# A change to a kernel

A Trainium2 kernel in raw Bass. Each change is traced through the code before it is run; then its result is given, and at the end why.

## The inputs

From the reference program:

~~~python
D_MODEL = 1024
BATCH = 1
SEQ = 256
DEPTH = 2
A_HEADS = 4
A_DK = 128
A_DV = 128
CONV_K = 4
B_HEADS = 4
B_DK = 128
B_DV = 128
CHUNK = 64
C_HEADS = 16
C_KV_HEADS = 4
C_GROUP = C_HEADS // C_KV_HEADS
C_HD = 64
WINDOW = 128
ROPE_THETA = 10000.0
D_FF = 4 * D_MODEL
PLE_DIM = 256
EPS = 1e-6
N_EVEN = (DEPTH + 1) // 2
N_ODD = DEPTH // 2
A_QK = A_HEADS * A_DK
A_V = A_HEADS * A_DV
B_QK = B_HEADS * B_DK
B_V = B_HEADS * B_DV
A_CONV_CH = 2 * A_QK + A_V
A_COLS = 2 * A_QK + A_V + 2 * A_HEADS + A_V
B_COLS = 2 * B_QK + B_V + 2 * B_HEADS + B_V
IN_COLS = A_COLS + B_COLS
MIX_AB = A_V + B_V
C_Q = C_HEADS * C_HD
C_KV = C_KV_HEADS * C_HD
C_COLS = C_Q + 2 * C_KV
F32 = jnp.float32
MEM_LEN = 256
N_HEADS_GROUP = 4
HEAD_DIM = 64
GROUP_WIDTH = N_HEADS_GROUP * HEAD_DIM
N_GROUPS = 5
MIX_WIDTH = N_GROUPS * GROUP_WIDTH
MLA_Q_RANK = 192
MLA_KV_RANK = 128
MLA_NOPE_DIM = 64
MLA_ROPE_DIM = 32
MLA_QK_DIM = MLA_NOPE_DIM + MLA_ROPE_DIM
DIFF_QK_DIM = HEAD_DIM // 2
MOBA_TOPK = 3
def setup_inputs(seed=0):
    out = dict(first_inputs(seed))
    for name, value in second_inputs(seed + 1).items():
        if name != "x":
            out[name + "_2"] = value
    return out
def setup_inputs(seed=0):
    import zlib
    import numpy as np
    out = dict(_drawn_inputs(seed))
    spreads = {}
    factors = {'i_bias_b': 64.0,
     'attn_norm_2': 3.189,
     'mem_norm_2': 8.0,
     'mla_cq_norm_2': 8.0,
     'mla_ckv_norm_2': 8.0,
     'mla_q_norm_2': 8.0,
     'mla_k_norm_2': 8.0,
     'fox_q_norm_2': 8.0,
     'fox_k_norm_2': 8.0,
     'moba_q_norm_2': 8.0,
     'moba_k_norm_2': 8.0,
     'diff_lambda_2': 5.048,
     'diff_q_norm_2': 8.0,
     'diff_k_norm_2': 8.0,
     'diff_sub_norm_2': 6.961,
     'mem_q_norm_2': 8.0,
     'mem_k_norm_2': 8.0,
     'ffn_conv_b_2': 8.0}
    for name, (base, spread) in spreads.items():
        noise = np.random.default_rng([zlib.crc32(name.encode()), seed]).standard_normal(out[name].shape)
        drawn = base * np.exp(spread * noise) if base else spread * noise
        out[name] = jnp.asarray(drawn.astype(out[name].dtype))
    for name, factor in factors.items():
        out[name] = (out[name] * factor).astype(out[name].dtype)
    return out
~~~

## The kernel

This version passes the check below. Parts that the changes do not touch are left out, as marked.

~~~python
import itertools
from collections import namedtuple
from contextlib import ExitStack
import numpy as np
import concourse.bass as bass
import concourse.mybir as mybir
F32 = mybir.dt.float32
I32 = mybir.dt.int32
F32R = mybir.dt.float32r
ACT = mybir.ActivationFunctionType
ALU = mybir.AluOpType
AXX = mybir.AxisListType.X
P = 128
SEQ = 256
NT = SEQ // P
D = 1024
DC = D // P
EPS = 1e-6
# ... lines 19 to 28 left out
DFF1 = 4096
DFF2 = 2816
# ... lines 31 to 40 left out
COLS = {}
# ... lines 42 to 44 left out
    COLS[_name] = _at
# ... lines 46 to 111 left out
        self.n, self.keys = 0, {}
    def __call__(self, *keys):
        self.n += self.step
        for key in keys:
# ... lines 116 to 118 left out
    def at(self, key):
        return self.sem, (self.step if self.counted is None else self.counted[key])
    def last(self):
        return self.sem, self.n
# ... lines 123 to 134 left out
class Banks:
    def __init__(self, psum, evacuated, engine):
        self.psum, self.evacuated, self.engine = psum, evacuated, engine
        self.filled, self.of, self.turn, self.held = [0] * 8, {}, 0, [False] * 8
    def fill(self, key, hold=False):
        while self.held[self.turn]:
            self.turn = (self.turn + 1) % 8
        b = self.turn
        self.turn = (b + 1) % 8
        if self.filled[b]:
            self.engine.wait_ge(self.evacuated[b], self.filled[b])
        assert key not in self.of, key
        self.filled[b] += 1
        self.of[key], self.held[b] = (b, self.filled[b]), hold
        return self.psum[b]
    def let_go(self, key):
        self.held[self.of[key][0]] = False
    def __getitem__(self, key):
        return self.psum[self.of[key][0]]
    def read(self, key):
        return self.evacuated[self.of[key][0]], 1
    def was_read(self, key):
        b, n = self.of[key]
        return self.evacuated[b], n
class Weights:
    def __init__(self, plan, raw, high, low, width):
        self.plan, self.raw, self.high, self.low, self.width = plan, raw, high, low, width
        self.n_raw, self.n_half = raw.shape[1] // width, high.shape[1] // (width // 2)
        self.parts = [(j, part) for j, p in enumerate(plan) for part in p["parts"]]
        self.first_part, n = [], 0
# ... lines 165 to 174 left out
    def halves(self, n):
        j, part = self.parts[n]
        a, b = part(self.raw_slot(j)).shape[1:]
        at = (n % self.n_half) * (self.width // 2)
        return [x[:, at:at + a * b].rearrange("p (k n) -> p k n", k=a) for x in (self.high, self.low)]
    def take(self, key):
        j = self.used
        assert self.plan[j]["key"] == key, (self.plan[j]["key"], key)
        self.used += 1
        return j
    def first(self, key, times=0):
        found = [self.first_part[j] for j, p in enumerate(self.plan) if p["key"] == key]
        return found[times]
def panel(key, w, k0, kc, n0, nn, by_columns=False):
    def view(slot):
        return slot.rearrange("p (k n) -> p k n", k=kc)
    def pieces(slot):
        return [(view(slot), w[k0 * P:(k0 + kc) * P, n0:n0 + nn].rearrange("(k p) n -> p k n", p=P))]
    if by_columns:
        parts = [lambda slot, i=i: view(slot)[:, :, i * nn // 2:(i + 1) * nn // 2] for i in range(2)]
    else:
        parts = [lambda slot, i=i: view(slot)[:, i * kc // 2:(i + 1) * kc // 2, :] for i in range(2)]
    return dict(key=key + (k0, n0), pieces=pieces, size=kc * nn, parts=parts)
def by_features(key, w, n0, n1):
    return [panel(key, w, 0, DC, n, 256, True) for n in range(n0, n1, 256)]
def by_tokens(key, w, n0, n1):
    return [panel(key, w, k, 4, n, min(512, n1 - n)) for n in range(n0, n1, 512) for k in (0, 4)]
def deep(key, w, chunks):
# ... lines 203 to 208 stand in the diff
        v = slot.rearrange("p (k n) -> p k n", k=DC)
        return [(v[:, :, i * 8:i * 8 + 8], w[:, c:c + 8].rearrange("(k p) n -> p k n", p=P))
                for i, c in enumerate((COL_BETA, COL_IF))]
    gates = [dict(key=("gates",), pieces=gate_pieces, size=DC * 16, parts=[lambda slot: slot.rearrange("p (k n) -> p k n", k=DC)])]
    plan = []
    for i, (key, n0) in enumerate(FEATURES_AB):
# ... lines 215 to 217 left out
    plan += deep(("out_ab",), T["w_out_ab"][0], OUT_AB)
    for layer in range(2):
        if layer:
            plan += sum([by_tokens(("qkv_c",), T["w_qkv_c"][0], n, n + 512) for n in (1024, 0, 512)], [])
# ... lines 222 to 228 stand in the diff
        def mla_pieces(slot, uq=uq, ukv=ukv):
            return [(slot[:, 0:384], uq[0:P, :]), (slot[0:64, 384:768], uq[P:192, :]), (slot[:, 768:1280], ukv)]
        plan += by_tokens(("in_2", l), T["w_in_2"][l], 0, 2048)
        plan.append(dict(key=("mla", l), pieces=mla_pieces, size=1280, parts=[]))
        plan += by_tokens(("in_2", l), T["w_in_2"][l], 2048, D_IN2)
        plan += deep(("o_2", l), T["w_o_2"][l], OUT_2)
# ... lines 235 to 241 stand in the diff
    shape.insert(axis, n)
    return ap.unsqueeze(axis).to_broadcast(shape)
def skewed(stages, n):
    for step in range(n + max(lag for lag, _ in stages)):
# ... lines 246 to 248 left out
def half(pair, index):
    return tuple(v[index] for v in pair)
# ... lines 251 to 256 left out
def shaped(v, *shape):
    names = "abcd"[:len(shape)]
    return v if len(shape) == 1 else v.rearrange("p (%s) -> p %s" % (" ".join(names), " ".join(names)),
                                                 **{k: n for k, n in zip(names, shape)})
def allocate(k, ctx):
    nc, scopes, n_cut = k.nc, {"left": [], "right": []}, [0]
    def sbuf(name, shape, dt=F32):
        return ctx.enter_context(nc.sbuf_tensor(name, shape, dt))
    def cut(name, *shape, dt=F32, side="left"):
        n_cut[0] += 1
        n = int(np.prod(shape))
        return shaped(scopes[side][-1].enter_context(nc.sbuf_tensor(f"{name}{n_cut[0]}", [P, n], dt, side=side))[:, :], *shape)
    def right(name, *shape, dt=F32):
        return cut(name, *shape, dt=dt, side="right")
    def pair(name, *shape, side="left"):
        return cut(name + "_high", *shape, dt=F32R, side=side), cut(name + "_low", *shape, dt=F32R, side=side)
# ... lines 273 to 276 left out
    k.consts, k.cols, k.rows = sbuf("consts", [P, N_KEPT]), sbuf("cols", [P, N_COLS]), sbuf("rows", [P, ROW_MAX])
    k.h, k.trig_table = sbuf("h", [P, DC, SEQ]), sbuf("trig", [P, 2, NT, 60])
    k.hT = sbuf("hT_high", [P, DC, SEQ], F32R), sbuf("hT_low", [P, DC, SEQ], F32R)
# ... lines 280 to 312 left out
    m.u, m.post_inv = shaped(m.both_gates, DC, SEQ), cut("post_inv", NT)
    close()
    k.ff1, k.ple, k.ff2, k.mix2 = [None, None], [None, None], [None, None], [None, None]
    for layer in range(2):
        if layer:
# ... lines 318 to 329 left out
            m.QK, m.k2, m.mx, m.den = [cut("QK", 3, SEQ) for _ in range(2)], cut("k2", 2, NT, P), cut("mx", 2, NT, 4), cut("den", 2, 4, 4)
            m.minus_sink = cut("minus_sink", CH)
            close()
# ... lines 333 to 342 stand in the diff
            close("right")
        close()
        scope()
        m = k.ple[layer] = Memory()
        m.hT, m.gate, m.emb = pair("gate_hT", DC, SEQ), cut("gate", 4, 512), cut("emb", 4, 512)
# ... lines 348 to 351 left out
        m.mixed = cut("mixed", 2, NT, 256)
        scope()
        m.hp, m.PT, m.squares, m.st, m.st2 = cut("hp", NT, D_IN2), cut("PT", 4, 4, P), [cut("squares", 1024), k.junk], cut("st", NT, 48), cut("st2", NT, 24)
# ... lines 355 to 357 left out
        m.hT, m.inv = k.hT, cut("inv", NT)
        m.fx, m.lf, m.gb, m.lm, m.fc, m.X = cut("fx", NT, 4), cut("lf", NT, 4), cut("gb", 4, NT, P), cut("lm", 68), cut("fc", NT, 4), cut("X", 4, 384)
        close("right")
        m.S = cut("S", 2, 4, 512)
# ... lines 362 to 371 left out
        m.hT, m.aT, m.pad, m.cv = k.hT, pair("aT", DFF2 // P, SEQ), cut("pad", 2, 2, SEQ + 2), cut("cv", 3, 2, SEQ)
# ... lines 373 to 381 left out
    k.eps, k.ident, k.ones, k.tri = const("eps"), const("ident"), const("causal3")[:, P:2 * P], const("causal3")
def tensor_product(k, out, x, w, first, last):
    (xh, xl), (wh, wl) = x, w
    k.E.matmul(out, xh, wh, start=first, stop=False)
    k.E.matmul(out, xh, wl, start=False, stop=False)
    return k.E.matmul(out, xl, wh, start=False, stop=last)
def tensor_transposes(k, key, blocks):
    bank = k.banks.fill(key)
    for i, src in enumerate(blocks):
        mm = k.E.transpose(bank[0:src.shape[-1], i * P:(i + 1) * P], src, k.ident)
    mm.then_inc(*k.s.products(key))
def tensor_feature_major(k, st, src, n):
    for c in range(0, n, 2):
        tensor_transposes(k, (st, "T", c), [src[:, t, (c + i) * P:(c + i + 1) * P] for i in range(2) for t in range(NT)])
def tensor_along_tokens(k, st, inv):
    bank = k.banks.fill((st, "factor"))
    k.E.wait_ge(*k.s.factored.at(st))
    for t in range(NT):
        mm = k.E.matmul(bank[:, t * P:(t + 1) * P], inv[:, t:t + 1].to_broadcast([P, P]), k.ident, start=True, stop=True)
    mm.then_inc(*k.s.products((st, "factor")))
def chunk_ready(k, st, c):
    key = ("mem" if st[0] == "mem" else st, "T", c - c % 2)
    return k.banks.was_read(key) if key in k.banks.of else k.s.residual_low.at((st, c // 2))
# ... lines 405 to 418 left out
    banks = [k.banks.fill((st, c)) for key, c in two]
    for ds in ((0,), (1,), (2, 3), (4, 5), (6, 7)):
        k.E.wait_ge(*(chunk_ready(k, st, ds[0]) if ds[0] else k.s.residual_low.at((st, "first"))))
        for n, bank, (key, c) in zip(ns, banks, two):
# ... lines 423 to 432 left out
def tensor_token_linear(k, st, key, xT, n0, nn, between=None):
    for _ in tensor_token_parts(k, st, key, xT, n0, nn):
        if between is not None:
            next(between, None)
def tensor_token_parts(k, st, key, xT, n0, nn, halved=False):
    banks = [k.banks.fill((st, n0, t), hold=True) for t in range(NT)]
    for k0 in (0, 4):
        n = k.w.first_part[k.w.take(key + (k0, n0))]
        for i in range(2):
# ... lines 442 to 447 left out
            for t in range(NT):
# ... lines 449 to 451 left out
                keys = ([("half", n + i)] if t else []) + ([(st, n0, t)] if last else [])
# ... lines 453 to 462 left out
def tensor_deep_panel(k, st, held, x, c0, key, ready, first, last, between=iter(())):
    n = k.w.first_part[k.w.take(key)]
    k.E.wait_ge(*ready)
    for b, i in [(b, i) for b in range(DC) for i in range(2)] if last else [(b, i) for i in range(2) for b in range(DC)]:
# ... lines 467 to 469 left out
        mm = tensor_product(k, held[b // 2][:, b % 2 * SEQ:(b % 2 + 1) * SEQ], half(w, np.s_[:, 0, b * P:(b + 1) * P]),
                            half(x, np.s_[:, c0 + i, :]), first and i == 0 and b % 2 == 0, last and i == 1 and b % 2 == 1)
        keys = [(st, "out", b // 2)] if last and i == 1 and b % 2 == 1 else []
# ... lines 473 to 480 left out
def tensor_pair_panels(k, st, p, xT, chunks, key, ready):
    bank = k.banks.fill((st, "out", p))
    for k0 in range(0, chunks, 8):
        n, nk = k.w.first_part[k.w.take(key + (k0, 256 * p))], min(8, chunks - k0) // 2
        for i in range(2):
            k.E.wait_ge(*k.s.weight_low.at(n + i))
            w = k.w.halves(n + i)
            for b in range(2):
                for d in range(nk):
                    c = k0 + i * nk + d
                    if p == 0 and b == 0:
                        k.E.wait_ge(*ready(c))
                    mm = tensor_product(k, bank[:, b * SEQ:(b + 1) * SEQ], half(w, np.s_[:, d, b * P:(b + 1) * P]), half(xT, np.s_[:, c, :]),
# ... lines 494 to 499 stand in the diff
    bank = k.banks.fill((st, "sums"))
    k.E.wait_ge(*pair_added(k, st, 2))
    for t in range(NT):
        for i in range(2):
            a = i * SEQ + t * P
            k.E.matmul(bank[:, t:t + 1], k.acc[:, a:a + P], k.ones[:, 0:1], start=(t == 0 and i == 0), stop=False)
    k.E.wait_ge(*k.s.pair_squares.at((st, 3)))
    for t in range(NT):
        for i in range(2):
            a = i * SEQ + t * P
            mm = k.E.matmul(bank[:, t:t + 1], k.sq[:, 1, a:a + P], k.ones[:, 0:1], start=False, stop=(t == 1 and i == 1))
    mm.then_inc(*k.s.products((st, "sums")))
# ... lines 512 to 518 left out
        mm = k.E.matmul(bank[:, 0:SEQ], k.ones, k.sq[:, 1, i * SEQ:(i + 1) * SEQ], start=False, stop=(i == 1))
    mm.then_inc(*k.s.products((st, "sums")))
def scalar_split(k, upto):
    w = k.w
    for n in range(w.split_high, min(upto + w.n_half, len(w.parts))):
        j = w.parts[n][0]
        k.A.wait_ge(*k.raw_landed[j % w.n_raw].at(j))
        if n >= w.n_half:
            k.A.wait_ge(*k.s.products.at(("half", n - w.n_half)))
        k.A.copy(w.halves(n)[0], w.raw_part(n)).then_inc(*k.s.weight_high(n))
        w.split_high = n + 1
def scalar_feature_major(k, st, n, dst, gain=None, free=None):
# ... lines 531 to 540 left out
def scalar_square_sum(k, key, src, total):
    if k.s.squares.n:
        k.A.wait_ge(*k.s.squares.last())
    k.A.activation(k.junk[:, 0:src.shape[-1]], src, ACT.Square, accum_out=total).then_inc(*k.s.squares(key))
# ... lines 545 to 552 left out
def scalar_token_linear(k, st, key, n0, evacuate, between=None):
    for k0 in (0, 4):
# ... lines 555 to 562 left out
def scalar_pair_square(k, st, p, src, bias=None):
# ... lines 564 to 569 left out
    dst = k.acc[:, :] if p == 0 else k.sq[:, p % 2, :]
# ... lines 571 to 575 left out
def scalar_sums_root(k, st, R):
    k.A.wait_ge(*k.s.products.at((st, "sums")))
    k.A.activation(R, k.banks[st, "sums"][:, 0:R.shape[-1]], ACT.Sqrt, bias=k.eps, scale=1.0 / D).then_inc(*k.banks.read((st, "sums")))
def scalar_out_squares(k, st, p, bias=None):
    k.A.wait_ge(*k.s.products.at((st, "out", p)))
    scalar_pair_square(k, (st, "post"), p, k.banks[st, "out", p][:, :], None if bias is None else bias[:, 2 * p:2 * p + 2])
def scalar_last_squares(k, st):
    scalar_pair_square(k, st, 3, k.h[:, 6:8, :].rearrange("p k n -> p (k n)"))
def scalar_residual(k, st, p, before, dst, gain, squares=True):
    src, high, first = k.h[:, 2 * p:2 * p + 2, :], dst[0], p == 0 and st[0] == "ff1"
    k.A.wait_ge(*(k.s.residual.at((before, "first")) if first else residual_after(k, before, p)))
    if gain is None:
        k.A.copy(high[:, 2 * p:2 * p + 2, :], src).then_inc(*k.s.residual_high((st, p)))
    else:
        last = k.A.activation(high[:, 2 * p, :], src[:, 0, :], ACT.Copy, scale=gain[:, 2 * p:2 * p + 1])
        if first:
            last.then_inc(*k.s.residual_high((st, "first")))
            k.A.wait_ge(*residual_after(k, before, p))
        k.A.activation(high[:, 2 * p + 1, :], src[:, 1, :], ACT.Copy, scale=gain[:, 2 * p + 1:2 * p + 2]).then_inc(*k.s.residual_high((st, p)))
    if squares and p < 3:
        scalar_pair_square(k, st, p, src.rearrange("p k n -> p (k n)"))
def vector_split(k, upto):
    w = k.w
    for n in range(w.split_low, min(upto + w.n_half, len(w.parts))):
        high, low = w.halves(n)
        k.V.wait_ge(*k.s.weight_high.at(n))
        k.V.tensor_tensor(low, w.raw_part(n), high.bitcast(F32), ALU.subtract).then_inc(*k.s.weight_low(n))
        w.split_low = n + 1
def vector_feature_major(k, st, n, dst, gain=None):
# ... lines 605 to 609 left out
            k.V.tensor_tensor(low[:, c:c + 2, :], bank, high[:, c:c + 2, :].bitcast(F32), ALU.subtract).then_inc(*k.banks.read((st, "T", c)))
# ... lines 611 to 614 left out
def vector_inverse(k, key, x):
    k.V.wait_ge(*k.s.root.at(key))
    k.V.reciprocal(x, x).then_inc(*k.s.inverse(key))
def vector_rms(k, st, r):
    k.V.wait_ge(*k.s.squares.at((st, NT - 1)))
    k.V.tensor_scalar(r, r, 1.0 / D, EPS, ALU.mult, ALU.add).then_inc(*k.s.mean(st))
    vector_inverse(k, st, r)
def vector_token_linear(k, key, n0, evacuate=None, between=None, evacuated_first=False):
    for k0 in (0, 4):
        n = k.w.first(key + (k0, n0))
        for i in range(2):
# ... lines 626 to 630 left out
                    evacuate(t)
            if last and evacuated_first:
                vector_split(k, n + i + 1)
# ... lines 634 to 639 stand in the diff
    k.V.reciprocal(R, R).then_inc(*k.s.factored(st))
def vector_out_gained(k, st, p, u, gain, bias=None):
    key, c = (st, "out", p), 2 * p
    k.V.wait_ge(*k.s.pair_squares.at(((st, "post"), p)))
    if bias is None:
        k.V.tensor_tensor(u[:, c:c + 2, :], k.banks[key][:, :].rearrange("p (k n) -> p k n", k=2), spread(gain[:, c:c + 2], 2, SEQ), ALU.mult
                          ).then_inc(*k.banks.read(key))
    else:
        k.V.tensor_scalar(u[:, c, :], k.banks[key][:, 0:SEQ], bias[:, c:c + 1], gain[:, c:c + 1], ALU.add, ALU.mult)
        k.V.tensor_scalar(u[:, c + 1, :], k.banks[key][:, SEQ:512], bias[:, c + 1:c + 2], gain[:, c + 1:c + 2], ALU.add, ALU.mult
                          ).then_inc(*k.banks.read(key))
def vector_residual(k, st, p, dst, gain):
    src, (high, low) = k.h[:, 2 * p:2 * p + 2, :], [v[:, 2 * p:2 * p + 2, :] for v in dst]
    first = p == 0 and st[0] == "ff1"
    k.V.wait_ge(*k.s.residual_high.at((st, "first" if first else p)))
    if gain is None:
        k.V.tensor_tensor(low, src, high.bitcast(F32), ALU.subtract).then_inc(*k.s.residual_low((st, p)))
    else:
        last = k.V.scalar_tensor_tensor(low[:, 0, :], src[:, 0, :], gain[:, 2 * p:2 * p + 1], high[:, 0, :].bitcast(F32), ALU.mult, ALU.subtract)
        if first:
            last.then_inc(*k.s.residual_low((st, "first")))
            k.V.wait_ge(*k.s.residual_high.at((st, p)))
        k.V.scalar_tensor_tensor(low[:, 1, :], src[:, 1, :], gain[:, 2 * p + 1:2 * p + 2], high[:, 1, :].bitcast(F32), ALU.mult, ALU.subtract
                                 ).then_inc(*k.s.residual_low((st, p)))
def vector_pairs_added(k, st):
    for p in (1, 2):
        k.V.wait_ge(*k.s.pair_squares.at((st, p)))
        if p == 2:
            k.V.wait_ge(*k.s.squares_added.at((st, 1)))
        k.V.tensor_tensor(k.acc[:, :], k.acc[:, :], k.sq[:, p % 2, :], ALU.add).then_inc(*k.s.squares_added((st, p)))
def vector_add_post(k, st, m, nst, dst, gain, splits=iter(())):
    post = (st, "post")
    vector_factor(k, post, m.post_inv)
    next(splits, None)
    k.V.wait_ge(*k.s.products.at((post, "factor")))
    factor = spread(k.banks[post, "factor"][:, 0:SEQ], 1, 2)
    def added(p):
        u, h = m.u[:, 2 * p:2 * p + 2, :], k.h[:, 2 * p:2 * p + 2, :]
        k.V.tensor_tensor(u, u, factor, ALU.mult).then_inc(*(k.s.step() if p < 3 else k.banks.read((post, "factor"))))
        k.V.wait_ge(*(k.s.step.last() if p < 3 else k.banks.was_read((post, "factor"))))
        k.V.tensor_tensor(h, h, u, ALU.add).then_inc(*k.s.residual((st, p)))
    def first_added(c):
        u, h = m.u[:, c, :], k.h[:, c, :]
        k.V.tensor_tensor(u, u, k.banks[post, "factor"][:, 0:SEQ], ALU.mult).then_inc(*k.s.step())
        k.V.wait_ge(*k.s.step.last())
# ... lines 685 to 696 stand in the diff
    vector_residual(k, nst, 2, dst, gain)
    vector_residual(k, nst, 3, dst, gain)
# ... lines 699 to 706 left out
def gpsimd_pairs_added(k, st):
    for p in (1, 2):
        k.G.wait_ge(*k.s.pair_squares.at((st, p)))
        if p == 2:
            k.G.wait_ge(*k.s.pairs_added.at((st, 1)))
        k.G.tensor_tensor(k.acc[:, :], k.acc[:, :], k.sq[:, p % 2, :], ALU.add).then_inc(*k.s.pairs_added((st, p)))
# ... lines 713 to 715 left out
    V, s = k.V, k.s
# ... lines 717 to 730 left out
def ff1_gain(k, layer):
    g0 = COLS["pre1"] + (layer * 2 + 1) * DC
    return k.cols[:, g0:g0 + DC]
def post_gain(k, layer, which):
    g0 = COLS["post1"] + (layer * 2 + which) * DC
    return k.cols[:, g0:g0 + DC]
# ... lines 737 to 740 left out
        mm = k.E.matmul(bank[:, i * SEQ:(i + 1) * SEQ], select[0:12, row, :], src[0:12, :], start=True, stop=True)
# ... lines 742 to 759 left out
        mm = k.E.matmul(bank[:, hd * P:(hd + 1) * P], x(hd), y(hd), start=True, stop=True)
# ... lines 761 to 769 left out
    E, s, m = k.E, k.s, k.ab
# ... lines 771 to 775 left out
        mm = tensor_product(k, bank[0:16, 0:SEQ], half(wg, np.s_[:, c, :]), half(m.top, np.s_[:, c, :]), c == 0, c == DC - 1)
# ... lines 777 to 791 left out
        tensor_transposes(k, ("ab raw", "T", c), [m.x[:, t, (c + i) * P:(c + i + 1) * P] for i in range(2) for t in range(NT)])
# ... lines 793 to 804 left out
    E, s, m = k.E, k.s, k.ab
# ... lines 806 to 814 left out
    E, s, m = k.E, k.s, k.ab
# ... lines 816 to 839 left out
    for _, n0 in FEATURES_AB:
# ... lines 841 to 894 left out
    for pair in range(2):
# ... lines 896 to 902 left out
    E, s, m = k.E, k.s, k.ab
    for _ in range(3):
# ... lines 905 to 908 left out
    for _ in range(3):
# ... lines 910 to 914 left out
    for _ in range(19):
# ... lines 916 to 920 left out
    E, s, m = k.E, k.s, k.ab
    E.wait_ge(*s.ident_landed.at("ident"))
    banks = [k.banks.fill(("ab", "T", c)) for c in range(0, DC, 2)]
# ... lines 924 to 935 left out
    for i, (key, n0) in enumerate(FEATURES_AB):
# ... lines 937 to 939 left out
    for n0, _, _ in SIDE_AB:
        for _ in tensor_token_parts(k, "ab", ("ab",), m.top, n0, 512, True):
            next(side, None)
    held, behind = tensor_hold(k, "ab"), tensor_behind_side(k)
    for k0 in OUT_AB:
        ready = k.banks.was_read(("ab a" if k0 < 4 else "ab b", "T", k0 % 4))
# ... lines 946 to 949 left out
    A, s, m = k.A, k.s, k.ab
    A.wait_ge(*s.gates.at("l8"))
    A.activation(m.l8, m.l8, ACT.Exp, scale=-1.0).then_inc(*s.logs("ab exp"))
# ... lines 953 to 955 left out
    A.activation(m.l8, m.l8, ACT.Ln, bias=1.0).then_inc(*s.logs("ab ln"))
def scalar_side(k):
    A, s, m = k.A, k.s, k.ab
# ... lines 959 to 966 left out
    A.activation(m.em, m.em, ACT.Exp, scale=-1.0).then_inc(*s.logs("ab em"))
# ... lines 968 to 977 left out
    for _ in range(4):
# ... lines 979 to 1008 left out
    for pair in range(2):
        k.A.wait_ge(*k.s.products.at(("ab h b", t, pair)))
        last = k.A.activation(k.ab.den[:, t, 2 * pair:2 * pair + 2], k.banks["ab h b", t, pair][:, P:2 * P + 2:P + 1], ACT.Abs)
# ... lines 1012 to 1374 left out
def tensor_feed_forward_1(k, layer):
    s, m, st = k.s, k.ff1[layer], ("ff1", layer)
    tensor_two_feature_linear(k, st, m.hT, (("up", layer, 0, 0), 0), (("up", layer, 0, 256), 2))
    tensor_sums(k, st)
    for n0 in range(512, DFF1, 256):
# ... lines 1380 to 1387 stand in the diff
        c, i = n0 // P, n0 // 256 % 2
        if c == 0:
            scalar_last_squares(k, st)
        scalar_split(k, k.w.first(("up", layer, 0, n0)) + 2)
        if c == 0:
            scalar_sums_root(k, st, m.R)
# ... lines 1394 to 1410 stand in the diff
        instruction.then_inc(*s.step())
        V.wait_ge(*s.step.last())
# ... lines 1413 to 1434 left out
def vector_feed_forward_1(k, layer):
    V, s, m, st = k.V, k.s, k.ff1[layer], ("ff1", layer)
    R = spread(m.R, 1, 2)
    for n0 in range(0, DFF1, 256):
        c, i = n0 // P, n0 // 256 % 2
        vector_split(k, k.w.first(("up", layer, 0, n0)) + 2)
        if c == 0:
            vector_factor(k, st, m.R)
            V.wait_ge(*s.factored.at(st))
# ... lines 1444 to 1449 left out
        V.wait_ge(*s.relu_square.at((st, c)))
        V.wait_ge(*s.relu_high.at((st, c)))
# ... lines 1452 to 1464 stand in the diff
        c, i = n0 // P, n0 // 256 % 2
        G.wait_ge(*k.banks.was_read((st, c)))
# ... lines 1467 to 1487 stand in the diff
    A, s, m, st, pst = k.A, k.s, k.ple[layer], ("gate", layer), ("p", layer)
    nst, gain = after_gate(k, layer)
    scalar_split(k, k.w.first(("ple", layer, 0, 0)) + 2)
    for i in (0, 2):
        A.wait_ge(*s.products.at((pst, "out", i)))
        A.copy(m.emb[:, i, :], k.banks[pst, "out", i][:, :]).then_inc(*k.banks.read((pst, "out", i)))
    for p in range(4):
# ... lines 1495 to 1498 left out
        A.activation(m.gate[:, p, :], k.banks[st, "out", p][:, :], ACT.Sigmoid).then_inc(*k.banks.read((st, "out", p)))
    scalar_residual(k, nst, 3, st, k.hT, gain)
def vector_gated_add(k, layer):
    V, s, m, st, pst = k.V, k.s, k.ple[layer], ("gate", layer), ("p", layer)
    nst, gain = after_gate(k, layer)
# ... lines 1504 to 1528 left out
def memory_gain(k, l):
    g0 = COLS["mem2"] + l * DC
# ... lines 1531 to 1545 left out
def vector_memory_turned(k):
    m = k.mem
    for c in range(0, DC, 2):
        bank = k.banks["mem", "T", c][:, :].rearrange("p (k n) -> p k n", k=2)
        k.V.wait_ge(*k.s.turned_high.at(("mem", c)))
        for l in range(2):
            gain, (high, low) = memory_gain(k, l), m.memT[l]
            k.V.scalar_tensor_tensor(low[:, c, :], bank[:, 0, :], gain[:, c:c + 1], high[:, c, :].bitcast(F32), ALU.mult, ALU.subtract)
            last = k.V.scalar_tensor_tensor(low[:, c + 1, :], bank[:, 1, :], gain[:, c + 1:c + 2], high[:, c + 1, :].bitcast(F32), ALU.mult, ALU.subtract)
# ... lines 1555 to 1590 left out
class Attention:
# ... lines 1592 to 1600 left out
    def last_scores(self, n):
        t, c0, nk = self.groups[n].tiles()[1]
# ... lines 1603 to 1615 left out
def tensor_attention(k, a, prepare, between=iter(())):
    E, s, m, st = k.E, k.s, a.m, a.st
    held = []
# ... lines 1619 to 1667 left out
    def out_products(n, late=False):
# ... lines 1669 to 1673 left out
        _, j, k0 = g.out
        ready = k.banks.was_read(((st, "out T", n), "T", 0))
# ... lines 1676 to 1697 left out
def scalar_attention(k, a, work=None, finish=None, between=iter(()), amid=lambda step: None):
# ... lines 1699 to 1703 left out
    def scores(n):
# ... lines 1705 to 1707 left out
        for t, c0, nk in g.tiles():
            A.wait_ge(*s.row_max.at((st, n, t)))
            for hh in range(4):
                e = A.activation(m.S[:, i, hh, c0:c0 + nk], m.S[:, i, hh, c0:c0 + nk], ACT.Exp,
                                 bias=m.mx[:, i, t, hh:hh + 1], accum_out=m.den[:, i, t, hh:hh + 1])
# ... lines 1713 to 2113 left out
def vector_mixer_2(k, l):
# ... lines 2115 to 2284 left out
    def finish(n, bank, rden, key):
# ... lines 2286 to 2292 left out
        elif n == 3:
# ... lines 2294 to 2304 left out
            for t in range(NT):
                x = m.d1[:, t, :].rearrange("p (n d) -> p n d", n=4)
                last = V.tensor_tensor(x, x, spread(m.st2[:, t, 0:4], 2, 64), ALU.mult)
            then(last)
            V.scalar_tensor_tensor(a.groups[3].out[0], m.d1, 1.0 - lam_init, spread(row("sub"), 1, NT), ALU.mult, ALU.mult
                                   ).then_inc(*s.mixed((st, 3)))
# ... lines 2311 to 2319 left out
def ff2_gain(k, l):
    g0 = COLS["ffn2"] + l * DC
    return k.cols[:, g0:g0 + DC]
def tensor_feed_forward_2(k, l):
    m, st = k.ff2[l], ("ff2", l)
    for n0 in range(0, DFF2, 256):
        tensor_feature_linear(k, st, ("ff_gate", l, 0, n0), m.hT, ("gate", n0 // P))
# ... lines 2327 to 2345 stand in the diff
        c, i = n0 // P, n0 // 256 % 3
        if c == 0:
# ... lines 2348 to 2351 left out
        A.wait_ge(*s.conv.at((st, c, 1)))
        A.activation(m.cv[:, i, :, :], m.cv[:, i, :, :], ACT.Silu).then_inc(*s.silu((st, c)))
# ... lines 2354 to 2371 stand in the diff
    cw, cb = COLS["fconv_w"] + l * 66, COLS["fconv_b"] + l * 22
    for n0 in range(0, DFF2, 256):
        c, i, q = n0 // P, n0 // 256 % 3, n0 // 256 % 2
        vector_split(k, k.w.first(("ff_gate", l, 0, n0)) + 2)
        if c == 0:
            vector_factor(k, st, m.R)
            V.wait_ge(*s.factored.at(st))
# ... lines 2379 to 2385 left out
        if c >= 6:
            V.wait_ge(*s.active.at((st, c - 6)))
        before = [None, None]
        for tap in range(3):
            for j in range(2):
                at = cw + tap * 22 + c + j
                src, dst, w = m.pad[:, q, j, tap:tap + SEQ], m.cv[:, i, j, :], k.cols[:, at:at + 1]
                if tap == 0:
                    V.tensor_scalar(dst, src, w, k.cols[:, cb + c + j:cb + c + j + 1], ALU.mult, ALU.add).then_inc(*s.conv((st, c, j, tap)))
# ... lines 2395 to 2400 left out
        V.wait_ge(*s.products.at(key))
        V.wait_ge(*s.gate_scaled.at((st, c)))
# ... lines 2403 to 2418 stand in the diff
    G.memset(m.pad[:, :, :, 0:2], 0.0).then_inc(*s.padding(st))
    G.wait_ge(*s.factored.at(st))
    for n0 in range(0, DFF2, 256):
# ... lines 2422 to 2471 left out
def sync_program(k):
    Y, s, w = k.Y, k.s, k.w
    Y.dma_start(k.consts[:, 0:N_FIRST], k.T["consts"][:, 0:N_FIRST]).then_inc(*s.ident_landed("ident"))
    Y.dma_start(k.ab.x[:, 0, :], k.T["x"][0, 0:P, :]).then_inc(*s.x_landed_0("x"))
    Y.dma_start(k.ab.x[:, 1, :], k.T["x"][0, P:SEQ, :]).then_inc(*s.x_landed_1("x"))
    Y.dma_start(k.cols[:, :], k.T["cols"]).then_inc(*s.cols_landed("cols"))
    for j in range(len(w.plan)):
        if j == w.n_raw:
            Y.dma_start(k.consts[:, N_FIRST:N_KEPT], k.T["consts"][:, N_FIRST:N_KEPT]).then_inc(*s.inputs_landed("inputs"))
            Y.dma_start(k.pos_i[:, :], k.T["positions"]).then_inc(*s.later_landed("positions"))
            select = CONST["select"][0]
            Y.dma_start(k.consts_ab[:, 0:select - N_KEPT], k.T["consts"][:, N_KEPT:select]).then_inc(*s.later_landed("masks"))
            Y.dma_start(k.consts_ab[0:12, select - N_KEPT:], k.T["consts"][0:12, select:]).then_inc(*s.later_landed("later"))
        if j >= w.n_raw:
            before = w.plan[j - w.n_raw]
            if before["parts"]:
                Y.wait_ge(*s.weight_low.at(w.first_part[j - w.n_raw] + len(before["parts"]) - 1))
            else:
                Y.wait_ge(*s.products.at(("mla used", before["key"][1])))
# ... lines 2491 to 2501 stand in the diff
        k.nc, k.T, k.out = nc, T, out
        k.E, k.A, k.V, k.G, k.Y = nc.tensor, nc.scalar, nc.vector, nc.gpsimd, nc.sync
# ... lines 2504 to 2521 left out
def kernel(**inputs):
# ... lines 2523 to 2526 left out
    cols = [columns(inputs["norm_gains"][layer, which]) for layer in range(2) for which in (0, 2)]
# ... lines 2528 to 2580 left out
~~~

## The check

Each version is built for the chip and then run in the instruction-level simulator with its race detector on. The run must end, and the outputs must be finite and agree with the reference within bounds. A version can fail by a data race, a semaphore race, a deadlock, NaN or inf, wrong values, a read of memory that it has not written, or a refusal by the build. The simulator fills memory that was never written with NaN and refuses most reads of bytes that still belong to an earlier tile.

## Change 1, to the kernel above

~~~diff
--- before.py
+++ after.py
@@ -203,6 +203,8 @@
     return [panel(key, w, k, 2, 0, D) for k in chunks]
 def by_pairs(key, w, chunks):
     return [panel(key, w, k, min(8, chunks - k), n, 256) for n in range(0, D, 256) for k in range(0, chunks, 8)]
+def deep_by_tokens(key, w, chunks):
+    return [panel(key, w, k, min(4, chunks - k), n, 512) for n in range(0, D, 512) for k in range(0, chunks, 4)]
 def weight_plan(T):
     w = T["w_in_ab"][0]
     def gate_pieces(slot):
@@ -222,7 +224,7 @@
             plan += sum([by_tokens(("mem_kv", l), T["mem_w_kv_2"][l], 0, 512) for l in range(2)], [])
             plan += deep(("o_c",), T["w_o_c"][0], range(0, DC, 2))
         plan += by_features(("up", layer), T["w_up"][layer], 0, DFF1)
-        plan += by_pairs(("down", layer), T["w_down"][layer], DFF1 // P)
+        plan += deep_by_tokens(("down", layer), T["w_down"][layer], DFF1 // P)
         plan += deep(("ple", layer), T["w_ple"][layer], [0]) + by_pairs(("ple_gate", layer), T["w_ple_gate"][layer], DC)
     for l in range(2):
         uq, ukv = T["mla_w_uq_2"][l], T["mla_w_ukv_2"][l]
@@ -235,7 +237,7 @@
         for n in range(0, DFF2, 256):
             plan += by_features(("ff_gate", l), T["ffn_w_gate_2"][l], n, n + 256)
             plan += by_features(("ff_up", l), T["ffn_w_up_2"][l], n, n + 256)
-        plan += by_pairs(("down_2", l), T["ffn_w_down_2"][l], DFF2 // P)
+        plan += (deep_by_tokens if l else by_pairs)(("down_2", l), T["ffn_w_down_2"][l], DFF2 // P)
     return plan
 def spread(ap, axis, n):
     shape = list(ap.shape)
@@ -333,10 +335,11 @@
             close("right")
         scope()
         m = k.ff1[layer] = Memory()
-        both = cut("r", 2048)
+        m.hT, m.aT, both = k.hT, pair("aT", DFF1 // P, SEQ), cut("r", 2048)
         m.r, m.sq = [shaped(both[:, i * 1024:(i + 1) * 1024], 2, 512) for i in range(2)]
-        m.hT, m.aT, m.u = k.hT, pair("aT", DFF1 // P, SEQ), shaped(both, DC, SEQ)
+        m.u = shaped(both, NT, D)
         m.R, m.post_inv, m.pt, m.pT = cut("factor", SEQ), cut("post_inv", NT), cut("pt", NT, 256), pair("pT", 2, SEQ)
+        m.ss = cut("square_sums", 2, NT)
         if layer == 0:
             scope("right")
             m.ang, m.turns = right("ang", NT, 60), right("turns", NT, 60)
@@ -494,6 +497,24 @@
                                         c == 0 and b == 0, c == chunks - 1 and b == 1)
             done = [(st, "out", p)] if k0 + 8 >= chunks and i == 1 else []
             mm.then_inc(*k.s.products(("half", n + i), *done))
+def tensor_deep_by_tokens(k, st, n0, x, chunks, key, ready):
+    banks = [k.banks.fill((st, "out", n0, t), hold=True) for t in range(NT)]
+    for k0 in range(0, chunks, 4):
+        n, nk = k.w.first_part[k.w.take(key + (k0, n0))], min(4, chunks - k0) // 2
+        for i in range(2):
+            k.E.wait_ge(*k.s.weight_low.at(n + i))
+            w = k.w.halves(n + i)
+            for t in range(NT):
+                for d in range(nk):
+                    c = k0 + i * nk + d
+                    if n0 == 0 and t == 0:
+                        k.E.wait_ge(*ready(c))
+                    mm = tensor_product(k, banks[t][:, :], half(x, np.s_[:, c, t * P:(t + 1) * P]), half(w, np.s_[:, d, :]), c == 0, c == chunks - 1)
+                keys = ([("half", n + i)] if t else []) + ([(st, "out", n0, t)] if c == chunks - 1 else [])
+                if keys:
+                    mm.then_inc(*k.s.products(*keys))
+    for t in range(NT):
+        k.banks.let_go((st, "out", n0, t))
 def pair_added(k, st, p):
     return (k.s.pairs_added if st[-1] == "post" else k.s.squares_added).at((st, p))
 def tensor_sums_by_token(k, st):
@@ -634,6 +655,8 @@
             if between is not None:
                 next(between, None)
 def residual_after(k, st, p):
+    if st[0] == "ff1":
+        return k.banks.was_read(((st, "post"), "T", 2 * p))
     return k.banks.was_read((st, "out", p)) if st[0] in ("m2", "ff2") else k.s.residual.at((st, p))
 def vector_factor(k, st, R):
     k.V.wait_ge(*k.banks.was_read((st, "sums")))
@@ -685,12 +708,9 @@
         k.V.tensor_tensor(h, h, u, ALU.add).then_inc(*k.s.residual((st, "first") if c == 0 else (st, 0)))
     first_added(0)
     first_added(1)
-    if nst[0] == "ff1":
-        vector_residual(k, nst, 0, dst, gain)
-        next(splits, None)
+    vector_residual(k, nst, 0, dst, gain)
+    next(splits, None)
     added(1)
-    if nst[0] != "ff1":
-        vector_residual(k, nst, 0, dst, gain)
     vector_residual(k, nst, 1, dst, gain)
     added(2)
     added(3)
@@ -1380,8 +1400,8 @@
         tensor_feature_linear(k, st, ("up", layer, 0, n0), m.hT, n0 // P)
     k.E.wait_ge(*s.p_landed.at(layer))
     tensor_feature_major(k, ("p", layer), m.pt, 2)
-    for p in range(4):
-        tensor_pair_panels(k, st, p, m.aT, DFF1 // P, ("down", layer), lambda c: s.active.at((st, c - c % 2)))
+    for n0 in (0, 512):
+        tensor_deep_by_tokens(k, st, n0, m.aT, DFF1 // P, ("down", layer), lambda c: s.active.at((st, c - c % 2)))
 def scalar_feed_forward_1(k, layer):
     A, s, m, st = k.A, k.s, k.ff1[layer], ("ff1", layer)
     for n0 in range(0, DFF1, 256):
@@ -1394,17 +1414,38 @@
         A.wait_ge(*k.banks.was_read((st, c)))
         A.activation(m.aT[0][:, c:c + 2, :].rearrange("p k n -> p (k n)"), m.r[:, i, :], ACT.Square).then_inc(*s.relu_high((st, c)))
     scalar_feature_major(k, ("p", layer), 2, m.pT)
-    for p in range(4):
-        for k0 in range(0, DFF1 // P, 8):
-            scalar_split(k, k.w.first(("down", layer, k0, 256 * p)) + 2)
-        scalar_out_squares(k, st, p)
-        if layer == 0 and p == 1:
+    for k0 in range(0, DFF1 // P, 4):
+        scalar_split(k, k.w.first(("down", layer, k0, 0)) + 2)
+        if layer == 0 and k0 == 16:
             for which in range(2):
                 A.wait_ge(*s.angles.at(which))
                 A.activation(k.trig_table[:, which, :, :], k.trig_table[:, which, :, :], ACT.Sin).then_inc(*s.trig(which))
-    scalar_sums_root(k, (st, "post"), m.post_inv)
+    first = k.w.first(("down", layer, 0, 512))
+    scalar_split(k, first)
+    scalar_half_squares(k, st, m, 0)
+    A.activation(m.post_inv, k.ones[:, 0:NT], ACT.Sqrt).then_inc(*s.root((st, "post begun")))
+    for k0 in range(4, DFF1 // P, 4):
+        scalar_split(k, k.w.first(("down", layer, k0, 512)))
+    last = k.w.first(("ple", layer, 0, 0))
+    scalar_split(k, last - 1)
+    scalar_half_squares(k, st, m, 512)
+    scalar_split(k, last)
+    for t in range(NT):
+        key = (st, "out", 512, t)
+        A.wait_ge(*s.factored.at((st, "post")))
+        A.activation(m.u[:, t, 512:D], k.banks[key][:, :], ACT.Copy, scale=m.post_inv[:, t:t + 1]).then_inc(*k.banks.read(key))
     for p in range(4):
         scalar_residual(k, ("gate", layer), p, st, k.ple[layer].hT, None, False)
+def scalar_half_squares(k, st, m, n0):
+    A, s = k.A, k.s
+    for t in range(NT):
+        key = (st, "out", n0, t)
+        A.wait_ge(*s.products.at(key))
+        scalar_square_sum(k, key, k.banks[key][:, :], m.ss[:, n0 // 512, t:t + 1])
+        if n0:
+            A.wait_ge(*s.mean.at((st, "half")))
+            A.wait_ge(*s.squares.last())
+            A.activation(m.post_inv[:, t:t + 1], m.ss[:, 1, t:t + 1], ACT.Sqrt, bias=m.ss[:, 0, t:t + 1], scale=1.0 / D).then_inc(*s.root((st, t)))
 def vector_turn_tables(k):
     V, s, m = k.V, k.s, k.ff1[0]
     def then(instruction):
@@ -1452,13 +1493,39 @@
         high, low = [v[:, c:c + 2, :].rearrange("p k n -> p (k n)") for v in m.aT]
         V.tensor_tensor(low, m.sq[:, i, :], high.bitcast(F32), ALU.subtract).then_inc(*s.active((st, c)))
     vector_feature_major(k, ("p", layer), 2, m.pT)
+    for k0 in range(0, DFF1 // P, 4):
+        vector_split(k, k.w.first(("down", layer, k0, 0)) + 2)
+        if layer == 0 and k0 == 8:
+            vector_turn_tables(k)
+    vector_split(k, k.w.first(("down", layer, 0, 512)))
+    for t in range(NT):
+        key = (st, "out", 0, t)
+        V.wait_ge(*s.squares.at(key))
+        V.tensor_copy(m.u[:, t, 0:512], k.banks[key][:, :]).then_inc(*k.banks.read(key))
+    V.tensor_scalar(m.ss[:, 0, :], m.ss[:, 0, :], 1.0 / D, EPS, ALU.mult, ALU.add).then_inc(*s.mean((st, "half")))
+    for k0 in range(4, DFF1 // P, 4):
+        vector_split(k, k.w.first(("down", layer, k0, 512)))
+    last = k.w.first(("ple", layer, 0, 0))
+    vector_split(k, last - 1)
+    V.wait_ge(*s.root.at((st, 1)))
+    V.reciprocal(m.post_inv, m.post_inv).then_inc(*s.factored((st, "post")))
+    V.wait_ge(*s.factored.at((st, "post")))
+    for t in range(NT):
+        V.wait_ge(*k.banks.was_read((st, "out", 0, t)))
+        V.tensor_scalar(m.u[:, t, 0:512], m.u[:, t, 0:512], m.post_inv[:, t:t + 1], None, ALU.mult).then_inc(*s.mixed((st, t)))
+    vector_split(k, last)
+    gain = post_gain(k, layer, 1)
+    def added(p):
+        key = ((st, "post"), "T", 2 * p)
+        V.wait_ge(*s.products.at(key))
+        for c in (2 * p, 2 * p + 1):
+            op = V.scalar_tensor_tensor(k.h[:, c, :], k.banks[key][:, c % 2 * SEQ:(c % 2 + 1) * SEQ], gain[:, c:c + 1], k.h[:, c, :], ALU.mult, ALU.add)
+        op.then_inc(*k.banks.read(key))
     for p in range(4):
-        for k0 in range(0, DFF1 // P, 8):
-            vector_split(k, k.w.first(("down", layer, k0, 256 * p)) + 2)
-        vector_out_gained(k, st, p, m.u, post_gain(k, layer, 1))
-        if layer == 0 and p == 0:
-            vector_turn_tables(k)
-    vector_add_post(k, st, m, ("gate", layer), k.ple[layer].hT, None)
+        added(p)
+        if p:
+            vector_residual(k, ("gate", layer), p - 1, k.ple[layer].hT, None)
+    vector_residual(k, ("gate", layer), 3, k.ple[layer].hT, None)
 def gpsimd_feed_forward_1(k, layer):
     G, s, m, st = k.G, k.s, k.ff1[layer], ("ff1", layer)
     for n0 in range(0, DFF1, 256):
@@ -1467,21 +1534,21 @@
         if c >= 4:
             G.wait_ge(*s.active.at((st, c - 4)))
         G.tensor_tensor(m.sq[:, i, :], m.r[:, i, :], m.r[:, i, :], ALU.mult).then_inc(*s.relu_square((st, c)))
-    gpsimd_pairs_added(k, (st, "post"))
 def after_gate(k, layer):
     g0 = COLS["attn2"] if layer else COLS["pre1"] + 2 * DC
     return ("m2", 0) if layer else "c", k.cols[:, g0:g0 + DC]
 def tensor_gated_add(k, layer):
     E, s, m, st, pst = k.E, k.s, k.ple[layer], ("gate", layer), ("p", layer)
     held = tensor_hold(k, pst)
-    def post_factor():
-        for _ in range(3):
-            yield
-        tensor_sums_by_token(k, (("ff1", layer), "post"))
-        for _ in range(3):
-            yield
-        tensor_along_tokens(k, (("ff1", layer), "post"), k.ff1[layer].post_inv)
-    tensor_deep_panel(k, pst, held, k.ff1[layer].pT, 0, ("ple", layer, 0, 0), k.banks.was_read((pst, "T", 0)), True, True, post_factor())
+    def post_turned():
+        fst, u = ("ff1", layer), k.ff1[layer].u
+        for p, steps in enumerate((7, 1, 3, 1)):
+            for _ in range(steps):
+                yield
+            for t in range(NT):
+                E.wait_ge(*(s.mixed.at((fst, t)) if p < 2 else k.banks.was_read((fst, "out", 512, t))))
+            tensor_transposes(k, ((fst, "post"), "T", 2 * p), [u[:, t, (2 * p + i) * P:(2 * p + i + 1) * P] for i in range(2) for t in range(NT)])
+    tensor_deep_panel(k, pst, held, k.ff1[layer].pT, 0, ("ple", layer, 0, 0), k.banks.was_read((pst, "T", 0)), True, True, post_turned())
     for p in range(4):
         tensor_pair_panels(k, st, p, m.hT, DC, ("ple_gate", layer), lambda c: s.residual_low.at((st, c // 2)))
 def scalar_gated_add(k, layer):
@@ -2327,19 +2394,27 @@
         if n0 == 0:
             tensor_sums(k, st)
         tensor_feature_linear(k, st, ("ff_up", l, 0, n0), m.hT, ("up", n0 // P))
-    for p in range(4):
-        tensor_pair_panels(k, st, p, m.aT, DFF2 // P, ("down_2", l), lambda c: k.s.active.at((st, c - c % 2)))
-        if l == 1 and p:
-            tensor_output(k, p - 1)
-    if l == 1:
-        tensor_output(k, 3)
-def tensor_output(k, p):
-    k.E.wait_ge(*residual_after(k, ("ff2", 1), p))
-    tensor_transposes(k, ("out", "T", p), [k.h[:, 2 * p + i, t * P:(t + 1) * P] for t in range(NT) for i in range(2)])
-def scalar_output(k, p):
-    k.A.wait_ge(*k.s.products.at(("out", "T", p)))
-    k.A.copy(k.ff2[1].out[:, :, 256 * p:256 * p + 256], k.banks["out", "T", p][:, :].rearrange("p (t n) -> p t n", t=NT)
-             ).then_inc(*k.banks.read(("out", "T", p)))
+    ready = lambda c: k.s.active.at((st, c - c % 2))
+    if l == 0:
+        for p in range(4):
+            tensor_pair_panels(k, st, p, m.aT, DFF2 // P, ("down_2", l), ready)
+    else:
+        for n0 in (0, 512):
+            tensor_residual_by_tokens(k, n0)
+            tensor_deep_by_tokens(k, st, n0, m.aT, DFF2 // P, ("down_2", l), ready)
+def tensor_residual_by_tokens(k, n0):
+    for t in range(NT):
+        tensor_transposes(k, ("residual", n0, t), [k.h[:, n0 // P + i, t * P:(t + 1) * P] for i in range(4)])
+def scalar_residual_by_tokens(k, n0):
+    for t in range(NT):
+        k.A.wait_ge(*k.s.products.at(("residual", n0, t)))
+        k.A.copy(k.ff2[1].out[:, t, n0:n0 + 512], k.banks["residual", n0, t][:, :]).then_inc(*k.banks.read(("residual", n0, t)))
+def vector_output(k, n0):
+    for t in range(NT):
+        key, out = (("ff2", 1), "out", n0, t), k.ff2[1].out[:, t, n0:n0 + 512]
+        k.V.wait_ge(*k.banks.was_read(("residual", n0, t)))
+        k.V.wait_ge(*k.s.products.at(key))
+        k.V.tensor_tensor(out, out, k.banks[key][:, :], ALU.add).then_inc(*k.banks.read(key))
 def scalar_feed_forward_2(k, l):
     A, s, m, st = k.A, k.s, k.ff2[l], ("ff2", l)
     for n0 in range(0, DFF2, 256):
@@ -2354,18 +2429,19 @@
         scalar_split(k, k.w.first(("ff_up", l, 0, n0)) + 2)
         A.wait_ge(*k.banks.was_read((st, ("up", c))))
         A.copy(m.aT[0][:, c:c + 2, :], m.cv[:, i, :, :]).then_inc(*s.gated_high((st, c)))
+    if l == 1:
+        for n0 in (0, 512):
+            scalar_residual_by_tokens(k, n0)
+            for k0 in range(0, DFF2 // P, 4):
+                scalar_split(k, k.w.first(("down_2", l, k0, n0)) + 2)
+        return
+    g0 = COLS["attn2"] + DC
     for p in range(4):
         for k0 in range(0, DFF2 // P, 8):
             scalar_split(k, k.w.first(("down_2", l, k0, 256 * p)) + 2)
         if p:
-            scalar_after_pair(k, l, p - 1)
-    scalar_after_pair(k, l, 3)
-def scalar_after_pair(k, l, p):
-    if l == 0:
-        g0 = COLS["attn2"] + DC
-        scalar_residual(k, ("m2", 1), p, ("ff2", 0), k.hT, k.cols[:, g0:g0 + DC])
-    else:
-        scalar_output(k, p)
+            scalar_residual(k, ("m2", 1), p - 1, st, k.hT, k.cols[:, g0:g0 + DC])
+    scalar_residual(k, ("m2", 1), 3, st, k.hT, k.cols[:, g0:g0 + DC])
 def vector_feed_forward_2(k, l):
     V, s, m, st = k.V, k.s, k.ff2[l], ("ff2", l)
     R = spread(m.R, 1, 2)
@@ -2403,16 +2479,21 @@
         V.tensor_tensor(m.cv[:, i, :, :], m.cv[:, i, :, :], k.banks[key][:, :].rearrange("p (k n) -> p k n", k=2), ALU.mult).then_inc(*k.banks.read(key))
         V.wait_ge(*s.gated_high.at((st, c)))
         V.tensor_tensor(m.aT[1][:, c:c + 2, :], m.cv[:, i, :, :], m.aT[0][:, c:c + 2, :].bitcast(F32), ALU.subtract).then_inc(*s.active((st, c)))
+    if l == 1:
+        for n0 in (0, 512):
+            for k0 in range(0, DFF2 // P, 4):
+                vector_split(k, k.w.first(("down_2", l, k0, n0)) + 2)
+            vector_output(k, n0)
+        return
     g0 = COLS["attn2"] + DC
     for p in range(4):
         for k0 in range(0, DFF2 // P, 8):
             vector_split(k, k.w.first(("down_2", l, k0, 256 * p)) + 2)
         vector_add_out(k, st, p)
-        if p and l == 0:
+        if p:
             vector_residual(k, ("m2", 1), p - 1, k.hT, k.cols[:, g0:g0 + DC])
-    if l == 0:
-        vector_residual(k, ("m2", 1), 3, k.hT, k.cols[:, g0:g0 + DC])
-        vector_pairs_added(k, ("m2", 1))
+    vector_residual(k, ("m2", 1), 3, k.hT, k.cols[:, g0:g0 + DC])
+    vector_pairs_added(k, ("m2", 1))
 def gpsimd_feed_forward_2(k, l):
     G, s, m, st = k.G, k.s, k.ff2[l], ("ff2", l)
     G.wait_ge(*s.residual_low.at((st, 3)))
@@ -2491,11 +2572,11 @@
         landed, pieces = k.raw_landed[j % w.n_raw], w.plan[j]["pieces"](w.raw_slot(j))
         for i, (dst, src) in enumerate(pieces):
             Y.dma_start(dst, src).then_inc(*(landed(j) if i == len(pieces) - 1 else landed()))
-    for p in range(4):
-        Y.wait_ge(*k.banks.was_read(("out", "T", p)))
-        Y.dma_start(k.out[0].rearrange("(t p) d -> p t d", p=P)[:, :, 256 * p:256 * p + 256], k.ff2[1].out[:, :, 256 * p:256 * p + 256]
-                    ).then_inc(*s.output_landed(p))
-    Y.wait_ge(*s.output_landed.at(3))
+    for n0 in (0, 512):
+        for t in range(NT):
+            Y.wait_ge(*k.banks.was_read((("ff2", 1), "out", n0, t)))
+            Y.dma_start(k.out[0][t * P:(t + 1) * P, n0:n0 + 512], k.ff2[1].out[:, t, n0:n0 + 512]).then_inc(*s.output_landed((n0, t)))
+    Y.wait_ge(*s.output_landed.at((512, 1)))
 def program(nc, T, out, counted=None):
     with ExitStack() as ctx:
         k = Kernel()
~~~

### Trace

1. The hunks, in order.
- `deep_by_tokens` adds [4 chunks x 512] panels. `weight_plan` uses them for both "down" layers and for "down_2" with l=1.
- `allocate` puts `aT` before `both`, makes `m.u` [NT, D] over `both`, and adds `m.ss` [2, NT].
- `tensor_deep_by_tokens` holds two PSUM banks per 512 columns. `residual_after` points "ff1" at transpose banks. `vector_add_post` loses a branch.
- The ff1 programs of TensorE, ScalarE and VectorE get token-major down products, with `squares`, `mean`, `root`, `factored` and `mixed`. GpSimd loses `gpsimd_pairs_added`.
- `tensor_gated_add` interleaves four transposes.
- ff2 l=1 transposes `h` into `out`, then adds the down products. Sync stores four [128, 512] blocks.

2. Weight panels. 4*512 = 2048 equals the old 8*256. For DFF1 (32 chunks), k0 = 0,4,..,28 for n0=0, then again for 512. `take(key + (k0, n0))` runs in that order. For DFF2 (22 chunks), the last panel has k0=20, kc=2 and nk=1; each part is [1, 512] and `w[:, d, :]` uses d=0 only. Chunk c = 20, then 21 = chunks-1, so the stop flag is met. This closes.

3. Product signals. With i=0 and t=0, `keys` is empty. With t=1 it holds the half. On the last half, t=0 signals `(st, "out", n0, 0)` and t=1 signals the half and `(st, "out", n0, 1)` in one increment. Each half is thus reported after its last reader. Start is set at c==0 once per bank, and each bank holds one group, so no `first_mm` clears another group (the Trainium skill's PSUM page says it clears the whole bank).

4. Do the eight banks go round? Let ff1 down start at bank X. n0=0 takes X, X+1; n0=512 takes X+2, X+3; the four held `pst` banks take X+4..X+7, whose earlier fills (the "p" transpose and the up products) are evacuated before any of the down banks is. The transposes then take X, X+1, X+2, X+3. X and X+1 are released by `V.tensor_copy(... 0:512)`, X+2 and X+3 by ScalarE's scaled copy. Each fill has one evacuating increment. The square sums read the same banks without an increment. Could they collide with the evacuation? VectorE waits `s.squares.at(key)`, and the later ScalarE copy waits `factored`, which follows `root`. No bank is read by two engines together.

5. ScalarE's statistics. The dummy `A.activation(m.post_inv, k.ones[:, 0:NT], ACT.Sqrt)` writes the two columns that the real roots write later. Is that pair ordered? Split copies and a square sum follow it, and `A.wait_ge(*s.squares.last())` waits for a later instruction of the same queue; the Trainium skill's PSUM page calls ScalarE and VectorE strict FIFO. The kernel signals its second activation for both in `scalar_residual`, which rests on the same property. The real root computes sqrt(ss1/D + (ss0/D + EPS)): `mean.at((st, "half"))` orders VectorE's rewrite of `ss[:, 0, :]`, and `squares.last()` orders `ss[:, 1, t]`. Both ss rows are written by `accum_out` before any read.

6. VectorE's normalisation. It waits `root.at((st, 1))`, which covers both columns, takes the reciprocal, waits on its own `factored`, then scales `u[:, t, 0:512]` after `was_read((st, "out", 0, t))`. ScalarE scales the other half after `factored`. Who still uses `both`? r is read by ScalarE (`relu_high`) and GpSimd (`relu_square`); VectorE waits both in every trip, the last c=30 included. sq is read by VectorE itself, and TensorE's products wait `active`. VectorE's writes to u follow `squares`, hence those products. ScalarE's writes follow VectorE's `factored`. No overlap stays unordered.

7. Does the split schedule deadlock? ScalarE splits to first(28,0)+2, equal to first(0,512), so the next `scalar_split(k, first)` adds nothing. It then squares the first half. VectorE reaches the same split point and waits `squares`; it then issues `mean` before its further splits. For k0=4..28 ScalarE waits, beside the raw data, halves of the previous panel only, and VectorE waits only the highs that ScalarE makes. `last - 1` is the final half: its predecessor is awaited before the second square sums, which need only products. `scalar_split(last)` needs raw data whose slot was released by an earlier panel; VectorE has split every part below last-1+n_half by then, so Sync is not blocked by the `root` wait. VectorE's `vector_split(last)` needs highs that ScalarE makes before its `factored` wait. No cycle appears.
The turn tables run at k0==8 on VectorE and the Sin at k0==16 on ScalarE. VectorE has already produced the lows needed for the intervening splits, so the order closes.

8. The transposes in `post_turned`. Steps (7,1,3,1) put p=0 in call 8, p=1 in call 9, p=2 in call 12 and p=3 in call 13. The panel's loop has 16 trips; the line that calls `next(between, None)` is left out, so one call per trip is not confirmed in print. The printed loop is flat over (b, i), where 16 calls suffice. For p<2 TensorE waits `mixed` for both t; for p>=2 it waits both 512 evacuations. Blocks are ordered i then t, so chunk c sits at c%2*SEQ + t*P, exactly what `added` slices. `gain` is per feature, and by then features are partitions.

9. Residual handshake. `added(p)` increments its bank after the second chunk of h. ScalarE's gate residual waits that through the new `residual_after`, and VectorE's `vector_residual(p-1)` waits `residual_high`. VectorE runs added(0), added(1), residual(0), so ScalarE can always advance. Neither waits for `emb`, which ScalarE and VectorE copy afterwards. `s.residual` for ff1 has no remaining printed waiter outside that function.

10. Does the moved layout expose u to the gate stage? `gate_hT` (4096 elements), `gate` and `emb` (2048 each) fill elements 0..8191 of that scope. `aT` high alone is 8192, and u starts at 16384. The gate stage's writes therefore fall on aT high, whose last TensorE reads precede the transposes. R, `post_inv`, `pt` and `pT` keep their offsets because r plus aT has the same total. `ss` adds 16 data bytes.

11. Removed square work. `scalar_out_squares`, `gpsimd_pairs_added` and the ff1 post sums go together, so no printed wait keeps a missing producer. `vector_add_post` still writes `residual` through `first_added` and `added`. The reuse waits in `scalar_pair_square` are left out; nothing printed names the removed sums.

12. ff2, l=1. Transposes of h need its final values: TensorE has consumed all of hT, whose lows VectorE made after h, and h is no longer changed there. Four blocks i give columns i*P, matching `out[:, t, n0:n0 + 512]`. VectorE waits the residual bank's evacuation, then the product, and adds in place with one PSUM input. Banks Y..Y+7 serve the eight fills. `out` is now written earlier; its allocation line is left out, and no printed line shows an overlap with aT. ScalarE's second residual copies come after the first half's splits, while lookahead feeds TensorE.

13. Output. Each DMA waits VectorE's evacuation of its own (n0, t); the four blocks are disjoint, and the final wait is the fourth count, which is the full total.

14. Weighing. No certain fault appears. The riskiest new access is TensorE's read of u written by two engines, closed by `s.mixed.at((fst, t)) if p < 2 else k.banks.was_read((fst, "out", 512, t))`. What remains is in left-out lines: the call count of `between`, the place of `out`, and the reuse waits of `k.acc`. The forecast is a pass.

Verdict before the run: it passes the check (chance of passing: 83 in 100).

### Result

The version passed the check. It also gave the right result on a Trainium2 chip.

## Why change 1 passed

A near version failed with a data race:

~~~text
RaceCondition: Single-core race (core 0)
WRITE(gate_hT_high53) without proper synchronization with prior op READ(r42) which is PE instruction #2339, but this WRITE is only synchronized with PE instructions through #2335.
Prior Instruction I-2766 :  PE Matmult wait:S[evacuated_1]>=16 out=[dt.float32@bank1_set:[[512, 128], [1, 128]]] in=[dt.float32@consts_set:[[1389, 128], [1, 128]], dt.float32@r42_set+256:[[2048, 128], [1, 128]]] start_tensor_calc=True stop_tensor_calc=True is_transpose=True tile_size=(128, 128) tile_position=(0, 0) 
[cut]
~~~

From that version to this one:

~~~diff
--- before.py
+++ after.py
@@ -336,7 +336,7 @@
         scope()
         m = k.ff1[layer] = Memory()
-        both = cut("r", 2048)
+        m.hT, m.aT, both = k.hT, pair("aT", DFF1 // P, SEQ), cut("r", 2048)
         m.r, m.sq = [shaped(both[:, i * 1024:(i + 1) * 1024], 2, 512) for i in range(2)]
-        m.hT, m.aT, m.u = k.hT, pair("aT", DFF1 // P, SEQ), shaped(both, NT, D)
+        m.u = shaped(both, NT, D)
         m.R, m.post_inv, m.pt, m.pT = cut("factor", SEQ), cut("post_inv", NT), cut("pt", NT, 256), pair("pT", 2, SEQ)
         m.ss = cut("square_sums", 2, NT)
~~~

The place most easily broken is memory reuse between the feed-forward scope and the gate scope. `scalar_residual` writes `gate_hT` for pair p once `k.banks.was_read(((st, "post"), "T", 2 * p))` holds. That wait covers only pair p's transposes, while TensorE still has later pairs of `u` to read.

The line that keeps it right is `m.hT, m.aT, both = k.hT, pair("aT", DFF1 // P, SEQ), cut("r", 2048)`. The `aT` pair fills elements 0 to 16383 and `u` starts at 16384. The printed gate buffers (2 x 2048 for `gate_hT`, 2048 each for `gate` and `emb`) fill 0 to 8191, inside `aT` high. Its last readers, the down products, come before all these transposes on TensorE.

The near version cut `r` first, so `gate_hT_high` lay on `u`. Its message names the write to `gate_hT_high53` and the transpose reading `r42_set+256`. That is chunk 2 of row 0, the first block of pair 1. The write, likely ScalarE's copy for pair 0, covers elements 0 to 511 and was synchronized only through #2335. #2339 fits one three-matmul product after pair 0's transposes. The rule, that a write must be ordered after every earlier read of its bytes, comes from the message.

The trace in hindsight. Step 10 decided it: it asked whether the moved layout exposes `u`, and its sums recount to 8192 for the gate buffers and 16384 for the start of `u`. Step 14 named the `mixed` wait as riskiest; the near run points to step 10's layout instead.

Step 8's open doubt, one `between` call per trip, likely closes: #2335 to #2339 leaves three instructions, one `tensor_product`, as the steps (7, 1, ...) give. The place of `out` (step 12) and the reuse waits in `scalar_pair_square` (step 11) rested on left-out lines; the pass shows no fault there in the simulator. The right result on the chip is separate evidence.

To carry over. When a change makes a buffer's reads last into the next scope's first writes, add up both scopes' offsets and check that each early write's wait covers all remaining reads of the bytes beneath it, not just those of its own index.
